# A change to a kernel

A Trainium2 kernel in raw Bass. Each change is traced through the code before it is run; then its result is given, and at the end why.

## The inputs

From the reference program:

~~~python
D_MODEL = 1024
BATCH = 1
SEQ = 256
DEPTH = 2
N_HEADS = 16
HEAD_DIM = D_MODEL // N_HEADS
NSA_KV_HEADS = 4
NSA_GROUP = N_HEADS // NSA_KV_HEADS
CMP_BLOCK = 32
CMP_STRIDE = 16
CMP_HIDDEN = 256
SEL_BLOCK = 64
SEL_TOPK = 16
WINDOW = 512
NSA_QBLOCK = 64
FOX_QBLOCK = 128
D_FF = int(round(8 * D_MODEL / 3 / 256)) * 256
N_BUCKETS = 32
MAX_DISTANCE = 128
N_A_LAYERS = DEPTH // 2
N_B_LAYERS = DEPTH - N_A_LAYERS
HD = N_HEADS * HEAD_DIM
KVD = NSA_KV_HEADS * HEAD_DIM
NSA_IN = HD + 6 * KVD + 3 * N_HEADS
EPS = 1e-6
NEG_INF = -1e30
SEL_FORCE = 1e4
kernel_name = 'yoco_nsa_fox_macaron_trunk'
_drawn_inputs = setup_inputs
def setup_inputs(seed: int = 0) -> dict:
    key = jax.random.key(seed)
    ks = jax.random.split(key, 17)
    nrm = jax.random.normal
    f32 = jnp.float32
    x = nrm(ks[0], (BATCH, SEQ, D_MODEL), f32)
    norm_g = 1.0 + 0.05 * nrm(ks[1], (DEPTH, 3, D_MODEL), f32)
    ffn_w_in = nrm(ks[2], (DEPTH, 2, D_MODEL, 2 * D_FF), f32) * D_MODEL ** -0.5
    ffn_w_out = nrm(ks[3], (DEPTH, 2, D_FF, D_MODEL), f32) * D_FF ** -0.5
    nsa_w_in = nrm(ks[4], (N_A_LAYERS, D_MODEL, NSA_IN), f32) * D_MODEL ** -0.5
    nsa_cmp_pos = 0.5 * nrm(ks[5], (N_A_LAYERS, 2, CMP_BLOCK, HEAD_DIM), f32)
    nsa_cmp_w1 = nrm(ks[6], (N_A_LAYERS, 2, CMP_BLOCK * HEAD_DIM, CMP_HIDDEN), f32) * (CMP_BLOCK * HEAD_DIM) ** -0.5
    nsa_cmp_w2 = nrm(ks[7], (N_A_LAYERS, 2, CMP_HIDDEN, HEAD_DIM), f32) * CMP_HIDDEN ** -0.5
    nsa_w_out = nrm(ks[8], (N_A_LAYERS, HD, D_MODEL), f32) * HD ** -0.5
    rel_bias = 0.5 * nrm(ks[9], (N_BUCKETS, N_HEADS), f32)
    kv_norm_g = 1.0 + 0.05 * nrm(ks[10], (D_MODEL,), f32)
    fox_w_kvf = jnp.concatenate([nrm(ks[11], (D_MODEL, 2 * HD), f32) * D_MODEL ** -0.5,
                                 0.1 * nrm(ks[12], (D_MODEL, N_HEADS), f32) * D_MODEL ** -0.5], axis=1)
    fox_b_f = 4.0 + 0.5 * nrm(ks[13], (N_HEADS,), f32)
    fox_w_q = nrm(ks[14], (N_B_LAYERS, D_MODEL, HD), f32) * D_MODEL ** -0.5
    fox_w_out = nrm(ks[15], (N_B_LAYERS, HD, D_MODEL), f32) * HD ** -0.5
    final_g = 1.0 + 0.05 * nrm(ks[16], (D_MODEL,), f32)
    return {'x': x, 'norm_g': norm_g, 'ffn_w_in': ffn_w_in, 'ffn_w_out': ffn_w_out,
            'nsa_w_in': nsa_w_in, 'nsa_cmp_pos': nsa_cmp_pos, 'nsa_cmp_w1': nsa_cmp_w1,
            'nsa_cmp_w2': nsa_cmp_w2, 'nsa_w_out': nsa_w_out, 'rel_bias': rel_bias,
            'kv_norm_g': kv_norm_g, 'fox_w_kvf': fox_w_kvf, 'fox_b_f': fox_b_f,
            'fox_w_q': fox_w_q, 'fox_w_out': fox_w_out, 'final_g': final_g}
def setup_inputs(seed=0):
    import zlib
    import numpy as np
    out = dict(_drawn_inputs(seed))
    spreads = {}
    factors = {'kv_norm_g': 4.158}
    for name, (base, spread) in spreads.items():
        noise = np.random.default_rng([zlib.crc32(name.encode()), seed]).standard_normal(out[name].shape)
        drawn = base * np.exp(spread * noise) if base else spread * noise
        out[name] = __import__('jax').numpy.asarray(drawn.astype(out[name].dtype))
    for name, factor in factors.items():
        out[name] = (out[name] * factor).astype(out[name].dtype)
    return out
~~~

## The kernel

This version passes the check below. Parts that the changes do not touch are left out, as marked.

~~~python
import math
from contextlib import ExitStack
import numpy as np
import concourse.bass as bass
from concourse import mybir
F32 = mybir.dt.float32
F32R = mybir.dt.float32r
BF16 = mybir.dt.bfloat16
ALU = mybir.AluOpType
ACT = mybir.ActivationFunctionType
AX = mybir.AxisListType
P = 128
SEQ, D = 256, 1024
NT = SEQ // P
KT = D // P
H, DH = 16, 64
G = 4
KVD = G * DH
DFF = 2816
FC = 256
NJ = DFF // FC
CMP_BLOCK, CMP_STRIDE, CMP_HIDDEN = 32, 16, 256
NCMP = (SEQ - CMP_BLOCK) // CMP_STRIDE + 1
GN = G * NCMP
HN = 8 * NCMP
NB, MAXD = 32, 128
NG = 3 * H
# ... lines 28 to 33 stand in the diff
FFN_UNITS = 3 * NJ
U_FFN0 = 0
# ... lines 36 to 46 left out
U_FFN = [U_FFN0, U_FFN1, U_FFN2, U_FFN3]
# ... lines 48 to 54 left out
    before = ADD_BEFORE[name]
# ... lines 56 to 65 left out
def yoco_trunk(nc, x, norm_g, ffn_w_in, ffn_w_out, nsa_w_in, nsa_cmp_pos, nsa_cmp_w1, nsa_cmp_w2,
               nsa_w_out, rel_bias, kv_norm_g, fox_w_kvf, fox_b_f, fox_w_q, fox_w_out, final_g, out):
    ctx = ExitStack()
    with ctx:
        def sb(name, shape, dt=F32):
            return ctx.enter_context(nc.sbuf_tensor(name, shape, dt))
        def ps(name):
            return ctx.enter_context(nc.psum_tensor(name, [P, 512], F32))
        def sem(name):
            return ctx.enter_context(nc.semaphore(name))
# ... lines 76 to 82 left out
        ghi = sb("ghi", [P, 2, SEQ], F32R)
        glo = sb("glo", [P, 2, SEQ], F32R)
# ... lines 85 to 92 stand in the diff
        flo = sb("flo", [P, 16, GN], F32R)
        low = sb("low", [P, 2048])
        gate_w = sb("gate_w", [P, KT, NG])
        fl_w = sb("fl_w", [P, KT, H])
        w2k = sb("w2k", [P, 2, 2, DH])
        w2v = sb("w2v", [P, 2, DH])
# ... lines 99 to 105 left out
        kcb = sb("kcb", [P, G, 2, NCMP])
# ... lines 107 to 110 left out
        ss = sb("ss", [P, 2 * NT])
        rstd = sb("rstd", [P, NT])
# ... lines 113 to 119 stand in the diff
        cmx = sb("cmx", [P, NT * H])
        csum = sb("csum", [P, NT * H])
        cw = sb("cw", [P, NT * H])
        cq = sb("cq", [P, NT, H])
        rstd_h = sb("rstd_h", [P, NT, H])
# ... lines 125 to 133 stand in the diff
        hidk = work[:, 2304:2304 + 2 * GN].rearrange("p (c n) -> p c n", c=2)
        hidv = work[:, 2432:2432 + 4 * HN].rearrange("p (c g r n) -> p c g r n", c=2, g=G, r=4)
        hidv_rows = work[:, 2432:2432 + 4 * HN].rearrange("p (c n) -> p c n", c=2)
        probs = work[:, 0:1536].rearrange("p (b n) -> p b n", b=2)
        pT = work[:, 1536:3072].rearrange("p (b h n) -> p b h n", b=2, h=2)
# ... lines 139 to 154 left out
        rows = low[0:H, 0:512]
        rfl = rows[:, 0:SEQ]
        raux = rows[:, SEQ:2 * SEQ]
# ... lines 158 to 163 left out
        acc = [ps(f"acc{i}") for i in range(4)]
        inb = [ps(f"inb{i}") for i in range(2)]
        tb = [ps(f"tb{i}") for i in range(2)]
# ... lines 167 to 174 left out
        s_const = sem("consts")
# ... lines 176 to 200 left out
        s_nat_a = sem("chunk_copied_act")
        s_nat_d = sem("chunk_copied_dve")
# ... lines 203 to 228 left out
        s_qk = sem("scores")
        s_max = sem("max_done")
        s_nmax = sem("negmax_ready")
# ... lines 232 to 238 stand in the diff
        s_oadd = sem("o_added")
        s_fa = sem("fl_abs_ready")
# ... lines 241 to 251 left out
        s_y = sem("y_ready")
        s_ya = sem("y_ready_act")
# ... lines 254 to 259 stand in the diff
        @block.sync
        def _(sp):
            def load(u, halves, number=None):
                if number is not None or u >= RING:
                    sp.wait_ge(s_lo, (u if number is None else number) - RING + 1)
                for dst, src in halves:
                    sp.dma_start(dst, src).then_inc(s_raw[u % RING], 16)
# ... lines 267 to 320 left out
        def _(pe):
# ... lines 322 to 398 left out
            def copied(n):
                pe.wait_ge(s_nat_a, n)
                pe.wait_ge(s_nat_d, n)
# ... lines 402 to 408 left out
            def ffn(f, following=None):
                b, n0, h0 = U_FFN[f], NJ * f, (NJ + 1) * f
# ... lines 411 to 413 left out
                if f == 0:
                    pe.wait_ge(s_setup, 2)
                    pe.wait_ge(s_const, 2)
# ... lines 417 to 450 left out
                hidden_turn(2 * (n0 + NJ), [1])
# ... lines 452 to 457 left out
            def tail(cols):
                for k in range(KT):
                    col = slice(k * cols, (k + 1) * cols)
# ... lines 461 to 463 left out
            def round_(r, parts):
# ... lines 465 to 467 left out
                for k, src in enumerate(parts):
                    for t in range(NT):
                        mm = pe.transpose(tb[r % 2][:, k * SEQ + t * P:k * SEQ + (t + 1) * P],
                                          src(t), ident[:, :])
# ... lines 472 to 474 left out
                           for g in (g0, g0 + 1)])
# ... lines 476 to 511 stand in the diff
                        scores(n0 + i + 1, kidx(i + 1), (i + 1) % 8)
                    if i in before:
                        before[i]()
                    if i < count:
                        turn_probs(n0 + i, n0)
                    if i >= 1:
                        values(n0 + i - 1, n0, v(i - 1))
                    if i in between:
                        between[i]()
# ... lines 521 to 548 left out
            pe.wait_ge(s_const, 1)
# ... lines 550 to 619 left out
            def cmp_layer2():
# ... lines 621 to 623 left out
                for e in range(2):
                    for c in range(2):
                        mm = pe.matmul(inb[1][0:HN, 64 + e * DH:64 + (e + 1) * DH],
# ... lines 627 to 629 left out
            def cmp_scores():
                pe.wait_ge(s_kcb, 1)
                for t in range(NT):
                    for p in range(H // 2):
                        c0 = t * H * NCMP + 2 * p * NCMP
                        mm = pe.matmul(inb[1][:, c0:c0 + 2 * NCMP], qT[:, p, t * P:(t + 1) * P],
                                       kcb[:, p // 2].rearrange("p u n -> p (u n)"), start=True, stop=True)
                mm.then_inc(s_sc, 1)
            def cmp_turn():
                pe.wait_ge(s_cp, 1)
                for t in range(NT):
                    for e in range(2):
                        c0 = (t * H + 8 * e) * NCMP
                        mm = pe.transpose(inb[1][0:HN, (2 * t + e) * P:(2 * t + e + 1) * P],
                                          pc[:, c0:c0 + HN], ident[:, :])
                mm.then_inc(s_cpt, 1)
            def cmp_values(c):
                t, e = CMP_PIECES[c]
                if c == 0:
                    pe.wait_ge(s_cpc, 1)
                else:
# ... lines 651 to 656 stand in the diff
            copied(5)
            pair_round(10, xn, 2)
            pair_round(11, xn, 3)
# ... lines 660 to 667 stand in the diff
                   13: lambda: turn_o(1, 0), 15: lambda: turn_o(2, 0)})
            project_out(U_NSA_OUT, 0, "ffn1")
# ... lines 670 to 699 left out
            pair_round(16, xn, 0)
            pair_round(17, xn, 1)
# ... lines 702 to 712 stand in the diff
            ffn(3)
        @block.scalar
        def _(act):
            def hi(u):
# ... lines 717 to 721 left out
                act.copy(whi[u % RING][:, :], raw[u % RING][:, :]).then_inc(s_hi, 1)
            def hi_loop(u, j):
                act.wait_ge(s_raw[u % RING], 32 * (j - 1) + 32 * (u // RING + 1))
                act.wait_ge(s_used, 3 * (j - 1) + u - RING + 1)
                act.copy(whi[u % RING][:, :], raw[u % RING][:, :]).then_inc(s_hi, 1)
            def squares(name, t):
# ... lines 728 to 731 left out
                act.activation(xn[:, t, :], xs[:, t, :], ACT.Square,
                               accum_out=ss[:, t:t + 1]).then_inc(s_sumsq, 1)
            def rms(name):
                act.wait_ge(s_sumsq, NT * NORMS.index(name) + NT)
                act.activation(ss[:, NT:2 * NT], ss[:, 0:NT], ACT.Sqrt, bias=epst[:, :],
# ... lines 737 to 739 left out
            def turned_half(name, t, e):
                tok = slice(t * P, (t + 1) * P)
                bank = tbanks[2 * t + e]
                act.wait_ge(s_tt, 4 * TURNS.index(name) + 2 * t + e + 1)
                for k in range(4):
                    g = GAIN[name] * KT + 4 * e + k
                    ins = act.mul(thi[:, 4 * e + k, tok], bank[:, k * P:(k + 1) * P], gains[:, g:g + 1])
                ins.then_inc(s_thi, 1)
# ... lines 748 to 763 left out
            def silu_tile(t):
                act.activation(sa[:, t, :], inb[t][:, 0:FC], ACT.Silu, scale=rstd[:, t:t + 1]).then_inc(s_silu, 1)
# ... lines 766 to 769 left out
            def hidden_hi(n):
                act.wait_ge(s_gt, n)
                act.copy(ghi[:, :, :].rearrange("p k n -> p (k n)"), tb[0][:, :]).then_inc(s_ghi, 1)
            def hidden_last_hi(n, t):
                act.wait_ge(s_gt, n)
                tok = slice(t * P, (t + 1) * P)
                act.copy(ghi_last[:, :, tok],
                         tb[0][:, :].rearrange("p (k n) -> p k n", k=2)[:, :, tok]).then_inc(s_ghi, 1)
# ... lines 778 to 800 left out
                hi(b + FFN_UNITS)
                hidden_last_hi(h0 + NJ + 1, 1)
# ... lines 803 to 808 stand in the diff
            def q_half(r, i):
                act.wait_ge(s_rt, r + 1)
                act.copy(qT[:, 2 * i, :], tb[r % 2][:, 0:SEQ]).then_inc(s_ra, 1)
            def exps(n):
                act.wait_ge(s_nmax, n + 1)
                for i in range(4):
# ... lines 815 to 825 stand in the diff
                    pt_copy(n0 + i)
                    if i + 1 < count:
                        exps(n0 + i + 1)
                    if i in between:
                        between[i]()
            for i, (dst, src) in enumerate([
# ... lines 832 to 835 left out
                act.dma_start(dst, src).then_inc(s_small[i], 16)
            act.wait_ge(s_const, 1)
            act.mul(junk[:, 2:3], epst[:, :], 1.0)
# ... lines 839 to 841 left out
            act.copy(whi[0][:, 0:UNIT // 2], raw[0][:, 0:UNIT // 2]).then_inc(s_half0, 1)
            act.copy(whi[0][:, UNIT // 2:UNIT], raw[0][:, UNIT // 2:UNIT]).then_inc(s_hi, 1)
# ... lines 844 to 854 left out
            act.copy(gwhi[:, 0:KT * NG], gate_w[:, :, :].rearrange("p k n -> p (k n)")).then_inc(s_tailw, 1)
            hi(U_NSA + 3)
            act.wait_ge(s_used, U_NSA + 2)
            act.mul(kd[:, 0, 0:2].rearrange("p k g u d -> p (k g) u d"),
                    inb[0][:, :].rearrange("p (g d) -> p g d", d=DH).unsqueeze(2)
                    .broadcast_to([P, 8, 2, DH]), rstd[:, 0:1]).then_inc(s_nat_a, 1)
            hi(U_NSA + 4)
            def kv_copy(bank, kind, a, used):
# ... lines 863 to 869 stand in the diff
                         tb[r % 2][0:DH, :].rearrange("p (g m s) -> p g m s", g=2, s=2)[:, :, :, 0]
                         ).then_inc(s_ra, 1)
            def window_hi(xk):
# ... lines 873 to 875 left out
                act.copy(win_hi, fsum[:, xk, :]).then_inc(s_fhi, 1)
# ... lines 877 to 881 left out
            def cmp_hidden_copy(xk):
                act.wait_ge(s_hidt, xk + 1)
                act.wait_ge(s_flo, 2)
                src = inb[0][:, 2 * xk * GN:(2 * xk + 2) * GN]
                if xk == 0:
                    act.copy(hidk.rearrange("p c n -> p (c n)"), src).then_inc(s_hidc, 1)
                    return
                for c in range(2):
                    ins = act.copy(hidv[:, c], src[:, c * GN:(c + 1) * GN].rearrange("p (g n) -> p g n", g=G)
                                   .unsqueeze(2).broadcast_to([P, G, 4, NCMP]))
                ins.then_inc(s_hidc, 1)
# ... lines 893 to 899 left out
            act.copy(gateT, acc[2][0:NG, 0:SEQ]).then_inc(s_tailc, 1)
# ... lines 901 to 903 left out
            for t in range(NT):
                ins = act.activation(gate[:, t, :], acc[3][:, t * NG:(t + 1) * NG], ACT.Sigmoid,
# ... lines 906 to 917 stand in the diff
            cmp_silu(0)
# ... lines 919 to 936 left out
            def cmp_copy():
                act.wait_ge(s_cpt, 1)
                act.copy(pcT.rearrange("p c n -> p (c n)"), inb[1][0:HN, :]).then_inc(s_cpc, 1)
            items(0, 16, {2: cmp_exp, 5: cmp_copy, 11: lambda: o_hi(0, 0), 13: lambda: o_hi(1, 0),
# ... lines 941 to 948 left out
            act.copy(gwhi[:, 0:KT * H], fl_w[:, :, :].rearrange("p k n -> p (k n)")).then_inc(s_tailw, 1)
            hi(U_KV + 3)
            act.wait_ge(s_used, U_KV + 2)
            act.mul(kf[:, 0, 0:CW], inb[0][:, :], rstd[:, 0:1]).then_inc(s_nat_a, 1)
# ... lines 953 to 956 left out
            act.activation(flog, fexp, ACT.Ln, bias=1.0).then_inc(s_flog, 1)
            hi(U_KV + 5)
# ... lines 959 to 974 stand in the diff
            hi(U_FFN2 + 2)
# ... lines 976 to 987 left out
            items(16, 8, {3: lambda: o_hi(0, 4), 5: lambda: o_hi(1, 4),
# ... lines 989 to 995 left out
            for t in range(NT):
                act.wait_ge(s_xadd, added("final", t, 0))
                act.activation(squares_out[:, 0:CW], xs[:, t, 0:CW], ACT.Square,
                               accum_out=half_sq[:, t:t + 1]).then_inc(s_fin, 1)
                act.wait_ge(s_fin, 3 * t + 1)
                act.activation(half_sq[:, NT + t:NT + t + 1], half_sq[:, t:t + 1], ACT.Identity,
                               bias=epst[:, :], scale=1.0 / D).then_inc(s_fin, 1)
                act.wait_ge(s_xadd, added("final", t, 1))
                act.activation(squares_out[:, CW:2 * CW], xs[:, t, CW:2 * CW], ACT.Square,
                               accum_out=ss[:, t:t + 1]).then_inc(s_fin, 1)
                act.wait_ge(s_fin, 3 * t + 3)
                act.activation(ss[:, NT + t:NT + t + 1], ss[:, t:t + 1], ACT.Sqrt,
                               bias=half_sq[:, NT + t:NT + t + 1], scale=1.0 / D).then_inc(s_rms, 1)
                act.wait_ge(s_rfin, t + 1)
                act.mul(xn[:, t, CW:2 * CW], xn[:, t, CW:2 * CW], rstd[:, t:t + 1]).then_inc(s_ya, 1)
        @block.vector
        def _(dve):
            steps = [0]
            def step(ins):
                steps[0] += 1
                ins.then_inc(s_step, 1)
                dve.wait_ge(s_step, steps[0])
# ... lines 1018 to 1027 left out
            def root(name):
                dve.wait_ge(s_rms, NORMS.index(name) + 1)
                step(dve.reciprocal(rstd[:, :], ss[:, NT:2 * NT]))
                dve.tensor_scalar(rstd_q[:, :], rstd[:, 0:1], SCALE, None, ALU.mult).then_inc(s_rstd, 1)
            def turned_half(name, t, e):
                tok = slice(t * P, (t + 1) * P)
                bank = tbanks[2 * t + e]
                dve.wait_ge(s_thi, 4 * TURNS.index(name) + 2 * t + e + 1)
                for k in range(4):
                    g = GAIN[name] * KT + 4 * e + k
                    ins = dve.scalar_tensor_tensor(
                        out=tlo[:, 4 * e + k, tok], in0=bank[:, k * P:(k + 1) * P], scalar=gains[:, g:g + 1],
                        in1=thi[:, 4 * e + k, tok].bitcast(F32), op0=ALU.mult, op1=ALU.subtract)
                ins.then_inc(s_tlo, 1)
# ... lines 1042 to 1057 left out
            def hidden_tile(n, t):
                dve.wait_ge(s_silu, n + 1)
                dve.scalar_tensor_tensor(out=gg[:, t, :], in0=inb[t][:, FC:2 * FC], scalar=rstd[:, t:t + 1],
                                         in1=sa[:, t, :], op0=ALU.mult, op1=ALU.mult).then_inc(s_g, 1)
# ... lines 1062 to 1074 left out
            def ffn(f):
                b, n0, h0 = U_FFN[f], NJ * f, (NJ + 1) * f
# ... lines 1077 to 1094 left out
            def ffn_add(f, t):
                for n in range(2):
# ... lines 1097 to 1100 left out
                    xc = xs[:, t, n * CW:(n + 1) * CW]
                    dve.scalar_tensor_tensor(out=xc, in0=acc[2 * t + n][:, :], scalar=0.5, in1=xc,
                                             op0=ALU.mult, op1=ALU.add).then_inc(s_xadd, 1)
            def mixer_add(name, b, c, t):
# ... lines 1105 to 1108 left out
                xc = xs[:, t, c * CW:(c + 1) * CW]
                dve.tensor_tensor(xc, acc[2 * c + t][:, :], xc, ALU.add).then_inc(s_xadd, 1)
            def chunk_q(bank, c, used):
                dve.wait_ge(s_used, used)
                dve.tensor_scalar(xn[:, 1, c * CW:(c + 1) * CW], bank[:, :], rstd[:, 1:2], SCALE,
                                  ALU.mult, ALU.mult).then_inc(s_nat_d, 1)
            def upper(r, dst):
                dve.wait_ge(s_rt, r + 1)
                dve.tensor_copy(dst, tb[r % 2][DH:P, :]).then_inc(s_rd, 1)
            def q_half(r, i):
                dve.wait_ge(s_rt, r + 1)
# ... lines 1120 to 1150 stand in the diff
                    g = gate[:, :, :].rearrange("p t (h c) -> p t h c", c=3)[:, :, 2 * p:2 * p + 2, branch]
                    step(dve.tensor_tensor(lw[:, :].rearrange("p (t h) -> p t h", t=2),
                                           linv[:, :].rearrange("p (t h) -> p t h", t=2), g, ALU.mult))
# ... lines 1154 to 1156 left out
                dve.tensor_tensor(dst, o, w[:, :].rearrange("p (t h) -> p t h", t=2).unsqueeze(3)
                                  .broadcast_to([P, 2, 2, DH]), ALU.mult).then_inc(s_on, 1)
            def items(n0, count, pair, table0, branch, between):
# ... lines 1160 to 1167 stand in the diff
                        between[i]()
            dve.wait_ge(s_setup_t, 1)
# ... lines 1170 to 1193 left out
            dve.tensor_scalar(kd[:, 1, 0:2].rearrange("p k g u d -> p (k g) u d"),
                              inb[1][:, :].rearrange("p (g d) -> p g d", d=DH).unsqueeze(2)
                              .broadcast_to([P, 8, 2, DH]), rstd[:, 1:2], None, ALU.mult).then_inc(s_nat_d, 1)
            lo(U_NSA + 4)
            def kv_copy(bank, kind, a, used):
# ... lines 1199 to 1205 stand in the diff
                                tb[r % 2][DH:P, :].rearrange("p (g m s) -> p g m s", g=2, s=2)[:, :, :, 1]
                                ).then_inc(s_rd, 1)
            def windows(xk):
                dve.wait_ge(s_ra, 2 * xk + 2)
                dve.wait_ge(s_rd, 2 * xk + 2)
                for th in range(2):
                    tok = k2[:, xk].rearrange("p g (n t) -> p t g n", t=8)[:, :, :, th:th + NCMP]
                    pos = posT[:, 16 * xk + 8 * th:16 * xk + 8 * th + 8].unsqueeze(2).unsqueeze(3)
                    ins = dve.tensor_tensor(
                        fsum[:, xk, th * 8 * GN:(th + 1) * 8 * GN].rearrange("p (t g n) -> p t g n", t=8, g=G),
                        tok, pos.broadcast_to([P, 8, G, NCMP]), ALU.add)
                ins.then_inc(s_fsum, 1)
# ... lines 1218 to 1227 left out
            odd_tokens(2)
            odd_tokens(3)
# ... lines 1230 to 1242 stand in the diff
            lo(U_NSA + 11)
            chunk_q(acc[3], 0, U_NSA + 10)
# ... lines 1245 to 1251 left out
            def cmp_keys_values():
                dve.wait_ge(s_biasc, 1)
                dve.wait_ge(s_cmp2, 1)
                for u in range(2):
                    dve.tensor_copy(kcb[u * DH:(u + 1) * DH, :, u, :],
                                    inb[1][u * DH:(u + 1) * DH, 0:GN].rearrange("p (g n) -> p g n", g=G))
                for e in range(2):
                    v = inb[1][0:HN, 64 + e * DH:64 + (e + 1) * DH].unsqueeze(1).broadcast_to([HN, 8, DH])
                    ins = dve.tensor_tensor(vblk[:, e], v,
                                            blkmask[:, :].unsqueeze(2).broadcast_to([HN, 8, DH]), ALU.mult)
                ins.then_inc(s_kcb, 1)
            pcr = pc.rearrange("p (r n) -> p r n", n=NCMP)
            def cmp_shift():
                dve.wait_ge(s_sc, 1)
                step(dve.tensor_tensor(pc, inb[1][:, 0:NT * H * NCMP],
                                       biasc.rearrange("p t h n -> p (t h n)"), ALU.add))
                step(dve.tensor_reduce(cmx[:, :], pcr, AX.X, ALU.max))
                dve.tensor_tensor(pcr, pcr, cmx[:, :].unsqueeze(2).broadcast_to([P, NT * H, NCMP]),
                                  ALU.subtract).then_inc(s_csh, 1)
            def cmp_probs():
                dve.wait_ge(s_cexp, 1)
                step(dve.tensor_reduce(csum[:, :], pcr, AX.X, ALU.add))
                for t in range(NT):
                    ins = dve.tensor_tensor(pc4[:, t], pc4[:, t],
                                            cmask01[:, t, :].unsqueeze(1).broadcast_to([P, H, NCMP]), ALU.mult)
                ins.then_inc(s_cp, 1)
# ... lines 1278 to 1283 left out
            def cmp_gated(c):
# ... lines 1285 to 1289 left out
                dve.tensor_tensor(ctmp, inb[1][:, :].rearrange("p (h d) -> p h d", h=8), w,
                                  ALU.mult).then_inc(s_cog, 1)
# ... lines 1292 to 1296 left out
            items(0, 16, lambda i: i % 8, lambda h: bias[:, h, P:2 * P], lambda i: 1 + i // 8,
# ... lines 1298 to 1313 left out
            dve.tensor_copy(rstd_h[:, :, :], rstd[:, :].unsqueeze(2).broadcast_to([P, NT, H])).then_inc(s_rstd_h, 1)
            lo(U_KV + 3)
            dve.wait_ge(s_used, U_KV + 2)
            dve.tensor_scalar(kf[:, 1, 0:CW], inb[1][:, :], rstd[:, 1:2], None, ALU.mult).then_inc(s_nat_d, 1)
            dve.wait_ge(s_tail, 2)
            step(dve.tensor_copy(raux, acc[3][0:H, 0:SEQ]))
            step(dve.tensor_tensor(rfl, acc[2][0:H, 0:SEQ], raux, ALU.mult))
            step(dve.tensor_scalar(rfl, rfl, bf[:, :], None, ALU.add))
            dve.scalar_tensor_tensor(out=raux, in0=rfl, scalar=-1.0, in1=rfl, op0=ALU.mult,
# ... lines 1323 to 1326 left out
            dve.tensor_scalar(kf[:, 1, CW:2 * CW], acc[1][:, :], rstd[:, 1:2], None, ALU.mult).then_inc(s_nat_d, 1)
            dve.wait_ge(s_flog, 1)
# ... lines 1329 to 1335 stand in the diff
            step(dve.tensor_tensor(flog, flog, fcor, ALU.add))
            step(dve.tensor_scalar(rfl, rfl, 0.0, None, ALU.min))
            step(dve.tensor_tensor(flog, rfl, flog, ALU.subtract))
            step(dve.memset(fcor, 1.0))
            lo(U_KV + 6)
# ... lines 1341 to 1356 stand in the diff
            ffn(2)
            boundary("fox", U_FOXQ + 1, lambda t: ffn_add(2, t))
# ... lines 1359 to 1369 left out
            items(16, 8, lambda i: i, lambda h: decay0[:, h, :], lambda i: None,
# ... lines 1371 to 1381 left out
            for t in range(NT):
# ... lines 1383 to 1385 left out
                step(dve.tensor_tensor(xn[:, t, :], xs[:, t, :], finalb, ALU.mult))
                dve.wait_ge(s_rms, NORMS.index("final") + t + 1)
                dve.reciprocal(rstd[:, t:t + 1], ss[:, NT + t:NT + t + 1]).then_inc(s_rfin, 1)
                dve.wait_ge(s_rfin, t + 1)
                dve.tensor_scalar(xn[:, t, 0:CW], xn[:, t, 0:CW], rstd[:, t:t + 1], None,
                                  ALU.mult).then_inc(s_y, 1)
        @block.gpsimd
        def _(pool):
            steps = [0]
            def step(ins):
                steps[0] += 1
                ins.then_inc(s_pstep, 1)
                pool.wait_ge(s_pstep, steps[0])
            pool.memset(epst[:, :], EPS)
            step(pool.memset(ident[:, :], 0.0))
            pool.affine_select(out=ident[:, :], in_=ident[:, :], compare_op=ALU.not_equal, fill=1.0, base=0,
                               pattern=[[-1, P]], channel_multiplier=1).then_inc(s_const, 1)
            pool.memset(zeros[:, :], 0.0)
            step(pool.memset(cmask[:, :], 0.0))
            pool.affine_select(out=cmask[:, :], in_=cmask[:, :], compare_op=ALU.is_ge, fill=NEG, base=0,
                               pattern=[[-1, P]], channel_multiplier=1)
            step(pool.memset(cmask01[:, :, :], 1.0))
# ... lines 1408 to 1411 left out
            step(pool.memset(blkmask[:, :], 1.0))
            step(pool.affine_select(out=blkmask[:, :], in_=blkmask[:, :], compare_op=ALU.is_ge, fill=0.0,
# ... lines 1414 to 1421 stand in the diff
                     (w2k[:, :, 1, :], nsa_cmp_w2[0, 0].rearrange("(c p) d -> p c d", p=P)),
                     (w2v[:, :, :], nsa_cmp_w2[0, 1].rearrange("(c p) d -> p c d", p=P)),
                     (bf[:, :], fox_b_f.rearrange("(h a) -> h a", a=1))]
            for dst, src in small:
                pool.dma_start(dst, src).then_inc(s_small2, 16)
            pool.wait_ge(s_setup, 2)
            starts = bucket_starts()
            for b in range(NB):
                near, far = starts[b], starts[b + 1] - 1
                pool.tensor_copy(rows[:, SEQ - 1 - far:SEQ - near],
                                 tbT[:, b:b + 1].broadcast_to([H, far - near + 1]))
            pool.memset(rows[:, SEQ:2 * SEQ], NEG).then_inc(s_rows, 1)
            pool.wait_ge(s_rows, 1)
            pool.dma_start(scratch_b.rearrange("c h m -> h c m"),
                           rows.unsqueeze(1).broadcast_to([H, 16, 512])).then_inc(s_rows_out, 16)
            pool.wait_ge(s_rows_out, 16)
            for h in range(H):
                pool.dma_start(bias[:, h, :], bass.AP(tensor=scratch_b.tensor, offset=h * 512 + P - 1,
# ... lines 1440 to 1442 left out
            step(pool.memset(biasc, NEG))
            end = CMP_BLOCK - 1
            pool.tensor_copy(biasc[:, 1], bias[:, :, end:end + (NCMP - 1) * CMP_STRIDE + 1:CMP_STRIDE])
            pool.tensor_copy(biasc[:, 0, :, 0:7],
                             bias[:, :, P + end:P + end + 6 * CMP_STRIDE + 1:CMP_STRIDE]).then_inc(s_biasc, 1)
# ... lines 1448 to 1463 left out
            for n in range(8, 16):
# ... lines 1465 to 1470 stand in the diff
            pool.dma_start(bias[:, :, :].rearrange("p h n -> p (h n)"),
# ... lines 1472 to 1476 left out
            for h in range(0, H, 4):
                d0, d1 = decay0[:, h:h + 4, :], bias[:, h:h + 4, :]
                step(pool.tensor_tensor(d0, d1[:, :, 0:P], cmask_h, ALU.add))
                pool.tensor_tensor(d0, d0, cq[:, 0, h:h + 4].unsqueeze(2).broadcast_to([P, 4, P]), ALU.add)
                step(pool.tensor_tensor(d1, d1, cq[:, 1, h:h + 4].unsqueeze(2).broadcast_to([P, 4, SEQ]),
# ... lines 1482 to 1501 left out
~~~

## The check

Each version is built for the chip and then run in the instruction-level simulator with its race detector on. The run must end, and the outputs must be finite and agree with the reference within bounds. A version can fail by a data race, a semaphore race, a deadlock, NaN or inf, wrong values, a read of memory that it has not written, or a refusal by the build. The simulator fills memory that was never written with NaN and refuses most reads of bytes that still belong to an earlier tile.

## Change 1, to the kernel above

~~~diff
--- before.py
+++ after.py
@@ -28,6 +28,8 @@
 EPS = 1e-6
 NEG = -1e30
 SCALE = DH ** -0.5
+VP = 2 * DH + 1
+OS = DH + 2
 CW = 512
 UNIT = 4 * CW
 RING = 3
@@ -85,8 +87,9 @@
         sa = sb("sa", [P, NT, FC])
         gg = sb("gg", [P, NT, FC])
         qT = sb("qT", [P, H // 2, SEQ])
-        nat = sb("nat", [P, 5120])
-        kblk = sb("kblk", [P, 2, 8, SEQ])
+        nat = sb("nat", [P, 4096])
+        kT = sb("kT", [P, 8, SEQ])
+        vx = sb("vx", [P, NT * H // 2 * VP])
         bias = sb("bias", [P, H, SEQ])
         work = sb("work", [P, 3072])
         fhi = sb("fhi", [P, 16, GN], F32R)
@@ -113,7 +116,6 @@
         rstd_q = sb("rstd_q", [P, 1])
         mx = sb("mx", [P, 4, 4])
         nmx = sb("nmx", [P, 4, 4])
-        lsum = sb("lsum", [P, 4, 4])
         linv = sb("linv", [P, 4])
         lw = sb("lw", [P, 4])
         gate = sb("gate", [P, NT, NG])
@@ -125,9 +127,9 @@
         bf = sb("bf", [H, 1])
         rel_s = sb("rel_s", [NB, H])
         kd = nat[:, 0:4096].rearrange("p (t k g u d) -> p t k g u d", t=NT, k=4, g=G, u=2)
-        vd = nat[:, 4096:5120].rearrange("p (t a n) -> p t a n", t=NT, a=2)
+        vd = vx[:, 0:NT * 4 * VP].rearrange("p (t a i n) -> p t a i n", t=NT, a=2, i=2)
         kf = nat[:, 0:2048].rearrange("p (t n) -> p t n", t=NT)
-        vf = nat[:, 2048:4096].rearrange("p (t n) -> p t n", t=NT)
+        vf = vx[:, :].rearrange("p (t i n) -> p t i n", t=NT, i=H // 2)
         k2 = work[:, 0:1024].rearrange("p (x g m) -> p x g m", x=2, g=G)
         fsum = work[:, 1024:1024 + 2 * 16 * GN].rearrange("p (x c) -> p x c", x=2)
         hid = work[0:GN, 768:768 + 2 * CMP_HIDDEN].rearrange("p (x n) -> p x n", x=2)
@@ -232,7 +234,6 @@
         s_exp = sem("probs_ready")
         s_pt = sem("probs_turned")
         s_pta = sem("pT_act")
-        s_ptd = sem("pT_dve")
         s_pv = sem("values_done")
         s_on = sem("o_gated")
         s_cadd = sem("cmp_added")
@@ -254,6 +255,7 @@
         s_out = sem("out_stored")
         s_step = sem("dve_step")
         s_pstep = sem("pool_step")
+        s_ones = sem("value_ones")
         scratch_b = nc.dram_tensor("bias_rows_dram", [16, H, 512], F32).ap()
         scratch_c = nc.dram_tensor("neg_c_dram", [H, SEQ], F32).ap()
         block = ctx.enter_context(nc.Block())
@@ -476,36 +478,43 @@
             def pair_round(r, m, i):
                 round_(r, [lambda t, p=p: m[:, t, p * P:(p + 1) * P] for p in (2 * i, 2 * i + 1)])
             def scores(n, kidx, p):
-                s1, s0 = acc[2 * (n % 2)], acc[2 * (n % 2) + 1]
-                pe.matmul(s1[:, :], qT[:, p, P:2 * P], kblk[:, :, kidx, :], start=True,
-                          stop=True).then_inc(s_qk, 1)
-                pe.matmul(s0[:, 0:2 * P], qT[:, p, 0:P], kblk[:, :, kidx, 0:P], start=True,
-                          stop=True).then_inc(s_qk, 1)
+                for t in (1, 0):
+                    keys = (t + 1) * P
+                    c0 = 0 if t else SEQ
+                    for h in range(2):
+                        rows = slice(h * DH, (h + 1) * DH)
+                        mm = pe.matmul(acc[2 * (n % 2) + h][:, c0:c0 + keys], qT[rows, p, t * P:(t + 1) * P],
+                                       kT[rows, kidx, 0:keys], start=True, stop=True)
+                mm.then_inc(s_qk, 1)
             def turn_probs(n, n_first):
                 pe.wait_ge(s_exp, 4 * n + 4)
                 if n > n_first:
-                    pe.wait_ge(s_pta, n)
-                    pe.wait_ge(s_ptd, n)
+                    pe.wait_ge(s_pta, 2 * n)
                 for h in range(2):
                     parts = [h * P, 2 * P + h * SEQ, 2 * P + h * SEQ + P]
                     for i, c in enumerate(parts):
                         mm = pe.transpose(tb[h][:, i * P:(i + 1) * P], probs[:, n % 2, c:c + P],
                                           ident[:, :])
                     mm.then_inc(s_pt, 1)
-            def values(n, n_first, v):
-                pe.wait_ge(s_pta, n + 1)
-                pe.wait_ge(s_ptd, n + 1)
+            def values(n, n_first, v_of):
+                pe.wait_ge(s_pta, 2 * n + 2)
                 if n > n_first:
                     pe.wait_ge(s_on, n)
                 for h in range(2):
-                    o = inb[0]
-                    mm = pe.matmul(o[:, h * DH:(h + 1) * DH], pT[:, n % 2, h, 0:P], v(0, h),
+                    ones_first, v = v_of(h)
+                    o0, o1 = [inb[0][:, (2 * t + h) * OS + 1 - ones_first:][:, 0:DH + 1] for t in range(NT)]
+                    mm = pe.matmul(o0, pT[:, n % 2, h, 0:P], v(0),
                                    start=True, stop=True)
                     for k in range(2):
-                        mm = pe.matmul(o[:, P + h * DH:P + (h + 1) * DH],
-                                       pT[:, n % 2, h, (1 + k) * P:(2 + k) * P], v(k, h),
+                        mm = pe.matmul(o1, pT[:, n % 2, h, (1 + k) * P:(2 + k) * P], v(k),
                                        start=k == 0, stop=k == 1)
                 mm.then_inc(s_pv, 1)
+            def nsa_values(i):
+                g = i % 8 // 2
+                c0 = g % 2 * DH
+                return lambda h: (g % 2, lambda k: vd[:, k, i // 8, g // 2, c0:c0 + DH + 1])
+            def fox_values(i):
+                return lambda h: (h, lambda k: vf[:, k, i, h * DH:(h + 1) * DH + 1])
             def items(n0, kidx, v, count, before, between):
                 for i in range(count + 1):
                     if i + 1 < count:
@@ -651,6 +660,7 @@
                     pe.wait_ge(s_cog, c)
                 pe.matmul(inb[1][:, :], pcT[:, 2 * t + e, :], vblk[:, e].rearrange("p h d -> p (h d)"),
                           start=True, stop=True).then_inc(s_co, 1)
+            pe.wait_ge(s_ones, 1)
             scores(0, 0, 0)
             pe.wait_ge(s_hidc, 2)
             cmp_layer2()
@@ -660,8 +670,7 @@
             def rounds_copied(n):
                 pe.wait_ge(s_ra, n)
                 pe.wait_ge(s_rd, n)
-            items(0, lambda i: i // 2, lambda i: (lambda k, h: vd[:, k, i // 8, (i % 8 // 2) * DH:
-                                                              (i % 8 // 2 + 1) * DH]), 16,
+            items(0, lambda i: i // 2, lambda i: nsa_values(i), 16,
                   {0: lambda: rounds_copied(12), 15: lambda: project_first(U_NSA_OUT, 0)},
                   {1: cmp_scores, 4: cmp_turn, 6: lambda: cmp_values(0), 7: lambda: cmp_values(1),
                    8: lambda: cmp_values(2), 9: lambda: cmp_values(3), 11: lambda: turn_o(0, 0),
@@ -702,11 +711,12 @@
             unit(U_FOXQ, 1, 1, inb)
             pe.wait_ge(s_ra, 17)
             pe.wait_ge(s_rd, 17)
+            pe.wait_ge(s_ones, 2)
             scores(16, 0, 0)
             copied(11)
             pair_round(18, xn, 2)
             pair_round(19, xn, 3)
-            items(16, lambda i: i, lambda i: (lambda k, h: vf[:, k, (2 * i + h) * DH:(2 * i + h + 1) * DH]), 8,
+            items(16, lambda i: i, fox_values, 8,
                   {0: lambda: rounds_copied(20), 7: lambda: project_first(U_FOX_OUT, 4)},
                   {3: lambda: turn_o(0, 4), 5: lambda: turn_o(1, 4), 7: lambda: turn_o(2, 4)})
             project_out(U_FOX_OUT, 4, "ffn3")
@@ -803,6 +813,12 @@
             def chunk_q(bank, c, used):
                 act.wait_ge(s_used, used)
                 act.mul(xn[:, 0, c * CW:(c + 1) * CW], bank[:, :], rstd_q[:, :]).then_inc(s_nat_a, 1)
+            def fox_values(c, bank):
+                for u in range(2):
+                    c0 = u * (DH + 1)
+                    ins = act.mul(vf[:, 0, 4 * c:4 * c + 4, c0:c0 + DH],
+                                  bank[:, :].rearrange("p (i u d) -> p i u d", i=4, u=2)[:, :, u, :], rstd[:, 0:1])
+                ins.then_inc(s_nat_a, 1)
             def lower(r, dst):
                 act.wait_ge(s_rt, r + 1)
                 act.copy(dst, tb[r % 2][0:DH, :]).then_inc(s_ra, 1)
@@ -815,11 +831,11 @@
                     t, h = divmod(i, 2)
                     c0, w = (h * P, P) if t == 0 else (2 * P + h * SEQ, SEQ)
                     act.activation(probs[:, n % 2, c0:c0 + w], probs[:, n % 2, c0:c0 + w], ACT.Exp,
-                                   bias=nmx[:, n % 4, i:i + 1],
-                                   accum_out=lsum[:, n % 4, i:i + 1]).then_inc(s_exp, 1)
+                                   bias=nmx[:, n % 4, i:i + 1]).then_inc(s_exp, 1)
             def pt_copy(n):
-                act.wait_ge(s_pt, 2 * n + 1)
-                act.copy(pT[:, n % 2, 0, :], tb[0][:, 0:3 * P]).then_inc(s_pta, 1)
+                for h in range(2):
+                    act.wait_ge(s_pt, 2 * n + h + 1)
+                    act.copy(pT[:, n % 2, h, :], tb[h][:, 0:3 * P]).then_inc(s_pta, 1)
             def items(n0, count, between):
                 exps(n0)
                 for i in range(count):
@@ -863,7 +879,12 @@
                 act.wait_ge(s_used, used)
                 act.mul(kd[:, 0, kind], bank[:, 0:KVD].rearrange("p (g d) -> p g d", d=DH).unsqueeze(2)
                         .broadcast_to([P, G, 2, DH]), rstd[:, 0:1])
-                act.mul(vd[:, 0, a, :], bank[:, KVD:2 * KVD], rstd[:, 0:1]).then_inc(s_nat_a, 1)
+                for u in range(2):
+                    c0 = u * (DH + 1)
+                    ins = act.mul(vd[:, 0, a, :, c0:c0 + DH],
+                                  bank[:, KVD:2 * KVD].rearrange("p (i u d) -> p i u d", i=2, u=2)[:, :, u, :],
+                                  rstd[:, 0:1])
+                ins.then_inc(s_nat_a, 1)
             def even_tokens(r):
                 act.wait_ge(s_rt, r + 1)
                 act.copy(k2[0:DH, r // 2, 2 * (r % 2):2 * (r % 2) + 2, :],
@@ -906,12 +927,12 @@
                                      scale=rstd[:, t:t + 1])
             ins.then_inc(s_gate, 1)
             for r in range(2):
-                lower(4 + r, kblk[0:DH, 0, 2 * r:2 * r + 2, :])
+                lower(4 + r, kT[0:DH, 2 * r:2 * r + 2, :])
             hi(U_NSA + 7)
             kv_copy(inb[0], 3, 1, U_NSA + 6)
             hi(U_NSA + 8)
             for r in range(2):
-                lower(6 + r, kblk[0:DH, 0, 4 + 2 * r:6 + 2 * r, :])
+                lower(6 + r, kT[0:DH, 4 + 2 * r:6 + 2 * r, :])
             hi(U_NSA + 9)
             window_hi(1)
             hi(U_NSA + 10)
@@ -959,16 +980,16 @@
             act.wait_ge(s_used, U_KV + 4)
             act.mul(kf[:, 0, CW:2 * CW], acc[0][:, :], rstd[:, 0:1]).then_inc(s_nat_a, 1)
             for i in range(2):
-                lower(12 + i, kblk[0:DH, 0, 2 * i:2 * i + 2, :])
+                lower(12 + i, kT[0:DH, 2 * i:2 * i + 2, :])
             hi(U_KV + 6)
             for i in range(2, 4):
-                lower(12 + i, kblk[0:DH, 0, 2 * i:2 * i + 2, :])
+                lower(12 + i, kT[0:DH, 2 * i:2 * i + 2, :])
             hi(U_KV + 7)
             act.wait_ge(s_used, U_KV + 6)
-            act.mul(vf[:, 0, 0:CW], inb[0][:, :], rstd[:, 0:1]).then_inc(s_nat_a, 1)
+            fox_values(0, inb[0])
             hi(U_KV + 8)
             act.wait_ge(s_tile0, TILE0.index("kv") + 1)
-            act.mul(vf[:, 0, CW:2 * CW], acc[0][:, :], rstd[:, 0:1]).then_inc(s_nat_a, 1)
+            fox_values(1, acc[0])
             turned("ffn2", 0)
             hi(U_KV + 9)
             turned("ffn2", 1)
@@ -1120,31 +1141,35 @@
                 dve.wait_ge(s_ra, r + 1)
                 dve.tensor_copy(qT[:, 2 * i + 1, :], tb[r % 2][:, SEQ:2 * SEQ]).then_inc(s_rd, 1)
             def add_max(n, p, table0):
+                if n >= 2:
+                    dve.wait_ge(s_pt, 2 * (n - 1))
+                dve.wait_ge(s_qk, n + 1)
                 for i in (2, 3, 0, 1):
                     t, h = divmod(i, 2)
-                    if h == 0:
-                        dve.wait_ge(s_qk, 2 * n + (1 if t else 2))
+                    bank = acc[2 * (n % 2) + h]
                     if t:
                         dst = probs[:, n % 2, 2 * P + h * SEQ:2 * P + (h + 1) * SEQ]
-                        src = acc[2 * (n % 2)][:, h * SEQ:(h + 1) * SEQ]
+                        src = bank[:, 0:SEQ]
                         tab = bias[:, 2 * p + h, :]
                     else:
                         dst = probs[:, n % 2, h * P:(h + 1) * P]
-                        src = acc[2 * (n % 2) + 1][:, h * P:(h + 1) * P]
+                        src = bank[:, SEQ:SEQ + P]
                         tab = table0(2 * p + h)
                     dve.tensor_tensor_reduce(dst, src, tab, 1.0, -3e38, ALU.add, ALU.max,
                                              mx[:, n % 4, i:i + 1]).then_inc(s_max, 1)
                 dve.wait_ge(s_max, 4 * n + 4)
                 dve.tensor_scalar(nmx[:, n % 4, :], mx[:, n % 4, :], -1.0, None, ALU.mult).then_inc(s_nmax, 1)
-            def pt_copy(n):
-                dve.wait_ge(s_pt, 2 * n + 2)
-                dve.tensor_copy(pT[:, n % 2, 1, :], tb[1][:, 0:3 * P]).then_inc(s_ptd, 1)
             def output(n, p, branch, direct):
                 if n:
                     dve.wait_ge(s_on, n)
                 dve.wait_ge(s_pv, n + 1)
-                step(dve.reciprocal(linv[:, :], lsum[:, n % 4, :]))
-                o = inb[0][:, 0:2 * P].rearrange("p (t h d) -> p t h d", t=2, h=2)
+                if branch is None:
+                    sums = inb[0][:, DH + 1:DH + 1 + 4 * OS].rearrange("p (t n) -> p t n", t=2)[:, :, 0:2]
+                else:
+                    c0 = 0 if p // 2 % 2 else DH + 1
+                    sums = inb[0][:, c0:c0 + 4 * OS].rearrange("p (t h d) -> p t h d", t=2, h=2)[:, :, :, 0]
+                step(dve.reciprocal(linv[:, :].rearrange("p (t h) -> p t h", t=2), sums))
+                o = inb[0][:, 1:1 + 4 * OS].rearrange("p (t h d) -> p t h d", t=2, h=2)[:, :, :, 0:DH]
                 if branch is None:
                     w, dst = linv, onat[:, :, 2 * p:2 * p + 2, :]
                 else:
@@ -1160,8 +1185,6 @@
                 for i in range(count + 1):
                     if i + 1 < count:
                         add_max(n0 + i + 1, pair(i + 1), table0)
-                    if i < count:
-                        pt_copy(n0 + i)
                     if i >= 1:
                         output(n0 + i - 1, pair(i - 1), branch(i - 1), i <= 8)
                     if i in between:
@@ -1199,7 +1222,19 @@
                 dve.wait_ge(s_used, used)
                 dve.tensor_scalar(kd[:, 1, kind], bank[:, 0:KVD].rearrange("p (g d) -> p g d", d=DH)
                                   .unsqueeze(2).broadcast_to([P, G, 2, DH]), rstd[:, 1:2], None, ALU.mult)
-                dve.tensor_scalar(vd[:, 1, a, :], bank[:, KVD:2 * KVD], rstd[:, 1:2], None, ALU.mult).then_inc(s_nat_d, 1)
+                for u in range(2):
+                    c0 = u * (DH + 1)
+                    ins = dve.tensor_scalar(vd[:, 1, a, :, c0:c0 + DH],
+                                            bank[:, KVD:2 * KVD].rearrange("p (i u d) -> p i u d", i=2, u=2)[:, :, u, :],
+                                            rstd[:, 1:2], None, ALU.mult)
+                ins.then_inc(s_nat_d, 1)
+            def fox_values(c, bank):
+                for u in range(2):
+                    c0 = u * (DH + 1)
+                    ins = dve.tensor_scalar(vf[:, 1, 4 * c:4 * c + 4, c0:c0 + DH],
+                                            bank[:, :].rearrange("p (i u d) -> p i u d", i=4, u=2)[:, :, u, :],
+                                            rstd[:, 1:2], None, ALU.mult)
+                ins.then_inc(s_nat_d, 1)
             def odd_tokens(r):
                 dve.wait_ge(s_rt, r + 1)
                 dve.tensor_copy(k2[DH:P, r // 2, 2 * (r % 2):2 * (r % 2) + 2, :],
@@ -1230,13 +1265,13 @@
             lo(U_NSA + 6)
             window_lo(0)
             for r in range(2):
-                upper(4 + r, kblk[DH:P, 1, 2 * r:2 * r + 2, :])
+                upper(4 + r, kT[DH:P, 2 * r:2 * r + 2, :])
             windows(1)
             lo(U_NSA + 7)
             kv_copy(inb[1], 3, 1, U_NSA + 6)
             lo(U_NSA + 8)
             for r in range(2):
-                upper(6 + r, kblk[DH:P, 1, 4 + 2 * r:6 + 2 * r, :])
+                upper(6 + r, kT[DH:P, 4 + 2 * r:6 + 2 * r, :])
             lo(U_NSA + 9)
             window_lo(1)
             lo(U_NSA + 10)
@@ -1329,7 +1364,7 @@
             step(dve.tensor_scalar(fcor, fexp, 1.0, None, ALU.add))
             step(dve.reciprocal(frec, fcor))
             for i in range(2):
-                upper(12 + i, kblk[DH:P, 1, 2 * i:2 * i + 2, :])
+                upper(12 + i, kT[DH:P, 2 * i:2 * i + 2, :])
             step(dve.tensor_scalar(fcor, fcor, -1.0, None, ALU.add))
             step(dve.tensor_tensor(fcor, fexp, fcor, ALU.subtract))
             step(dve.tensor_tensor(fcor, fcor, frec, ALU.mult))
@@ -1341,16 +1376,16 @@
             step(dve.tensor_tensor_scan(rfl, fcor, flog, 0.0, ALU.mult, ALU.add))
             dve.tensor_scalar(raux, rfl, -1.0, None, ALU.mult).then_inc(s_neg, 1)
             for i in range(2, 4):
-                upper(12 + i, kblk[DH:P, 1, 2 * i:2 * i + 2, :])
+                upper(12 + i, kT[DH:P, 2 * i:2 * i + 2, :])
             lo(U_KV + 7)
             dve.wait_ge(s_used, U_KV + 6)
-            dve.tensor_scalar(vf[:, 1, 0:CW], inb[1][:, :], rstd[:, 1:2], None, ALU.mult).then_inc(s_nat_d, 1)
+            fox_values(0, inb[1])
             dve.wait_ge(s_ct, 1)
             dve.tensor_copy(cq[:, :, :].rearrange("p t h -> p (t h)"), acc[2][:, 0:NT * H]).then_inc(s_cq, 1)
             lo(U_KV + 8)
             turned("ffn2", 0)
             dve.wait_ge(s_used, U_KV + 8)
-            dve.tensor_scalar(vf[:, 1, CW:2 * CW], acc[1][:, :], rstd[:, 1:2], None, ALU.mult).then_inc(s_nat_d, 1)
+            fox_values(1, acc[1])
             lo(U_KV + 9)
             turned("ffn2", 1)
             lo(U_FFN2 + 2)
@@ -1414,8 +1449,8 @@
                                     base=0, pattern=[[-NCMP, 8]], channel_multiplier=1))
             pool.affine_select(out=blkmask[:, :], in_=blkmask[:, :], compare_op=ALU.is_ge, fill=0.0,
                                base=NCMP - 1, pattern=[[NCMP, 8]], channel_multiplier=-1)
-            pool.memset(kcb[:, :, :, :], 0.0)
-            pool.memset(kblk[:, :, :, :], 0.0).then_inc(s_const, 1)
+            pool.memset(kcb[:, :, :, :], 0.0).then_inc(s_const, 1)
+            pool.memset(vx[:, :].rearrange("p (i n) -> p i n", n=VP)[:, 0:NT * 4, DH], 1.0).then_inc(s_ones, 1)
             small = [(gate_w[:, :, :], nsa_w_in[0, :, D + 6 * KVD:].rearrange("(k p) n -> p k n", p=P)),
                      (fl_w[:, :, :], fox_w_kvf[:, 2 * D:].rearrange("(k p) n -> p k n", p=P)),
                      (w2k[:, :, 0, :], nsa_cmp_w2[0, 0].rearrange("(c p) d -> p c d", p=P)),
@@ -1465,6 +1500,8 @@
                 pool.wait_ge(s_on, n + 1)
                 o = onat[:, :, 2 * (n % 8):2 * (n % 8) + 2, :]
                 pool.tensor_tensor(o, o, otmp[:, n % 2], ALU.add).then_inc(s_oadd, 1)
+            pool.wait_ge(s_pv, 16)
+            pool.memset(vx[:, :].rearrange("p (i n) -> p i n", n=VP)[:, :, DH], 1.0).then_inc(s_ones, 1)
             pool.wait_ge(s_neg, 1)
             pool.dma_start(scratch_c, raux).then_inc(s_cst, 16)
             pool.wait_ge(s_cst, 16)
~~~

### Trace

1. The hunks in order.
 - Constants `VP` = 129 and `OS` = 66.
 - `nat` shrinks to 4096; `kblk` becomes `kT` [P, 8, 256]; `vx` [P, 2064] is new; `lsum` goes; `vd` and `vf` become views of `vx`.
 - Semaphore `s_ptd` goes and `s_ones` comes.
 - PE: `scores` uses K = 64 halves and one `s_qk` per item; `turn_probs` and `values` count `s_pta` by two; the output in `inb[0]` gains a sum column; waits on `s_ones` appear before `scores(0…)` and `scores(16…)`.
 - ACT: `fox_values`, no `accum_out`, both pT halves copied, `kv_copy` split, `lower` into `kT`.
 - DVE: `add_max` has new waits and banks, `pt_copy` is gone, sums come from PSUM; `kv_copy`, `fox_values` and `upper` follow the layout.
 - Pool: the `kblk` memset goes, and two memsets of ones in `vx` appear.

2. Space. In floats per partition: nat -1024, kblk to kT -2048, vx +2064, lsum -16. The total falls by 1024 floats, so the allocation shrinks. `kd` still fits `nat[:, 0:4096]`, and `kf` fits 0:2048. Whether a left-out alias uses `nat` above 4096 or `kblk` is not shown.

3. Are all `vx` bytes that PE reads written? `vd` has 2*2*2 = 8 blocks of 129. ACT and DVE write columns 0..63 (u=0) and 65..128 (u=1). Pool writes column 64 of blocks 0..7 through `[:, 0:NT*4, DH]`. For group g, `g // 2` picks the block. With g even, columns 0..64 are V then one; with g odd, 64..128 are one then V. The writer's view `(i u d)` puts group 2i+u at block i, half u, which matches. `vf` has 16 blocks, and the second memset covers column 64 of all 16; chunk c fills pairs 4c..4c+3. `pe.wait_ge(s_ones, 1)` and `pe.wait_ge(s_ones, 2)` precede the reads. The second increment sits behind `pool.wait_ge(s_pv, 16)`, which needs PE past its first wait, so each count has one possible source.

4. Overwrites in `vx`. The second memset comes after the values of item 15 by `s_pv` 16. `fox_values` on ACT waits `s_used` at U_KV+6 or the tile-0 semaphore, signalled by PE work later than those values; matmuls complete in program order according to the Trainium skill's TensorE page. Pool's memset and these writes have no printed order between them, but column 64 is disjoint from 0..63 and 65..128, so no byte is shared.

5. Output layout in `inb[0]`. The block start is 66*(2t+h). With ones last, the output occupies start+1..start+65; with ones first, start..start+64. V sits at +1..+64 either way. In Fox, h=0 covers 1..65 and h=1 covers 66..130; t=1 covers 133..197 and 198..262. No overlap, and all is below 512. DVE reads Fox sums at 65, 66, 197, 198: the slice starts at 65, with stride 132 and two columns. NSA sums use c0 = 65 or 0 plus 66*(2t+h), and `p // 2 % 2` equals g%2. `o` starts at 1 with stride 66 and takes 64 columns. Everything lines up, and the largest slice end is 65+264 = 329.

6. Does a `start=True` in this bank harm a sum still open? Per head the order is o0 (start, stop), o1 k=0 (start), o1 k=1 (accumulate). No start falls between k=0 and k=1, so the cleared bits touch only finished groups, whose data remains.

7. Scores. For h=0, `qT[0:64]` and `kT[0:64]` go to acc[2*(n%2)]; for h=1, partitions 64..127 go to the next bank. The PSUM page warns of different row tiles writing one bank at once; here each row half has its own bank, closed by `acc[2 * (n % 2) + h]`. Columns are 0..255 for t=1 and 256..383 for t=0, as `add_max` reads. Operand starts 0 and 64 are legal row positions. The zero padding is no longer needed, since only one half is contracted. `lower` and `upper` fill kidx 0..3 then 4..7 on both halves for NSA, and 0..7 in four rounds for Fox.

8. Bank reuse by `scores`. At PE trip i, `scores(i+1)` follows `turn_probs(i-1)`, which waited `s_exp` 4(i-1)+4; those exps follow `s_nmax`, set after `s_max` 4(i-1)+4. At i=1, `scores(2)` writes acc[0], acc[1] after item 0's reads. At i=14, `scores(15)` follows item 13. The single `s_qk` increment sits on the last matmul of an item, and 24 calls give counts 1..24 for `wait_ge(s_qk, n + 1)`.

9. Removed DVE `pt_copy` took its wait on `s_pt` with it. Can `add_max(n)` overwrite probs slot n%2 while item n-2 is being transposed? The new wait is `s_pt` >= 2*(n-1): n=2 asks 2 (item 0 done), n=15 asks 28 (item 13), n=16 asks 30, n=17 asks 32, n=23 asks 44. Each equals the completed count of item n-2. That wait protects the slot.
 `mx` and `nmx` slots are four deep, hence older readers are finished too. Some `between` callees on DVE are left out; the printed cmp ones have their own semaphores.

10. pT and tb. ACT `pt_copy(n)` adds 2, so values(n) at 2n+2 and turn_probs(n) at 2n require items n and n-1 respectively. pT slot n%2 was last read by values(n-2), which PE issues before turn_probs(n); `s_pt` 2n+1 comes after it. At n=16, `rounds_copied(20)` runs in `before[0]` ahead of the transposes. ACT reads tb[0] while PE may write tb[1]: separate banks.
 pT's h=1 parts overlay fsum and the hidden copies: DVE `fsum` uses ended before `act.wait_ge(s_flo, 2)`, and PE's `cmp_layer2` precedes the first `s_pt`.

11. Can these waits form a cycle? DVE trip i calls add_max(i+1), needing turn_probs(i-1). On PE that lies behind values(i-3), needing output(i-4), already done; ACT then needs only exps of i-1. The old code waited for the stronger turn_probs(i) in each trip, so this ordering is looser. Pool's `s_pv` 16 comes after it already saw `s_on` 16.

12. `values(n)` still waits `s_on` n, and `output` increments it on its final DVE instruction, after the stepped reciprocal. DVE operands: reciprocal takes one PSUM input; the gated multiply pairs PSUM with SBUF. `s_const` still reaches 2, now on the `kcb` memset.

13. No fault appears in the printed lines. The riskiest new access is `add_max` rewriting probs without the old DVE copy, closed by `dve.wait_ge(s_pt, 2 * (n - 1))`; next is the second memset of ones, closed by `s_pv` 16 and `s_ones` 2. Left-out users of the altered counts remain a small risk. A pass is forecast.

Verdict before the run: it passes the check (chance of passing: 83 in 100).

### Result

The version passed the check. It also gave the right result on a Trainium2 chip.

## Why change 1 passed

A near version failed with a data race:

~~~text
PsumBankConflict: PSUM bank conflict (core 0): DVE READ(acc0) and the earlier PE WRITE(acc0) both use PSUM bank 0, partitions 0-31, and nothing orders them: the earlier instruction is PE instruction #1304 and engine DVE is only synchronized with PE instructions through #1303.
Prior Instruction I-1245 :  PE Matmult out=[dt.float32@acc0_set+256:[[512, 128], [1, 128]]] in=[dt.float32@kT_set:[[2048, 64], [1, 128]], dt.float32@qT_set:[[2048, 64], [1, 128]]] start_tensor_calc=True stop_tensor_calc=True tile_size=(64, 128) tile_position=(0, 0) 
[cut]
~~~

From that version to this one:

~~~diff
--- before.py
+++ after.py
@@ -486,5 +486,5 @@
                         mm = pe.matmul(acc[2 * (n % 2) + h][:, c0:c0 + keys], qT[rows, p, t * P:(t + 1) * P],
                                        kT[rows, kidx, 0:keys], start=True, stop=True)
-                    mm.then_inc(s_qk, 1)
+                mm.then_inc(s_qk, 1)
             def turn_probs(n, n_first):
                 pe.wait_ge(s_exp, 4 * n + 4)
@@ -1144,8 +1144,7 @@
                 if n >= 2:
                     dve.wait_ge(s_pt, 2 * (n - 1))
+                dve.wait_ge(s_qk, n + 1)
                 for i in (2, 3, 0, 1):
                     t, h = divmod(i, 2)
-                    if h == 0:
-                        dve.wait_ge(s_qk, 2 * n + (1 if t else 2))
                     bank = acc[2 * (n % 2) + h]
                     if t:
~~~

The easiest place to break is the new `scores` layout. Token tile 1 and token tile 0 of one head now share a bank: columns 0..255 and 256..383 of `acc[2 * (n % 2) + h]`. In the kernel before, `s1` and `s0` were separate banks, so the DVE could read one while PE filled the other, with two `s_qk` increments.

The near version kept an increment per token tile, and a DVE wait of `2 * n + (1 if t else 2)`. The first increment let the DVE read `acc0` while the tile 0 matmul into `acc0_set+256` was unordered. The message says exactly that: the DVE is synchronized through #1303, and #1304 writes the bank. The columns are disjoint, but the rule goes by bank and quadrant. The message shows it, and the Trainium skill's PSUM page states it for the chip, where it raises `PSUM_COLLISION`; no run of the near version on a chip is shown.

Here `mm.then_inc(s_qk, 1)` follows all four matmuls, and `dve.wait_ge(s_qk, n + 1)` stands before any read. Matmuls complete in program order by the TensorE page, so the one increment covers both banks. The next `scores` call that writes them, `scores(n + 2)`, follows `turn_probs(n)` and its `s_exp` wait, hence the DVE reads.

The trace in hindsight. The forecast was right. Step 8 decided most: it placed the single `s_qk` increment on the last matmul, matched it to `n + 1`, and ordered bank reuse through `s_exp`. It treated that as a count, though, and never asked whether the DVE reads columns 0..255 while PE writes 256..383 of the same bank; step 7 raised bank sharing only between two row tiles.



Step 13 named the `probs` slot as riskiest, whereas the near version broke at the score banks. Steps 4 and 10 rest partly on left-out lines, the `s_used` and `s_flo` increments. The pass settles step 2's doubt about unseen aliases for this build and run.

To carry over. When a change packs results of several matmuls into one PSUM bank, check that a VectorE read of any part waits for the last matmul into that bank and quadrant, or that the later matmuls into it wait for the read, even where the columns are disjoint.
